# A change to a kernel

A Trainium2 kernel in raw Bass. Each change is traced through the code before it is run; then its result is given, and at the end why.

## The inputs

From the reference program:

~~~python
D_MODEL = 1024
BATCH = 1
SEQ = 512
DEPTH = 1
DEC_BATCH = 8
DEC_SEQ = 8
PAST_LEN = 2048
PAGE_SIZE = 128
CONV_DIM = 512
CONV_WIDTH = 31
N_HEADS = 8
QK_NOPE = 64
QK_ROPE = 32
QK_HEAD = QK_NOPE + QK_ROPE
V_HEAD = 64
Q_LORA = 384
KV_LORA = 256
ROPE_BASE = 10000.0
SCALE = QK_HEAD ** -0.5
Q_BLOCK = 128
D_FF = 2816
EPS = 1e-6
IN_SPLITS = (2 * CONV_DIM,
             2 * CONV_DIM + Q_LORA,
             2 * CONV_DIM + Q_LORA + KV_LORA,
             2 * CONV_DIM + Q_LORA + KV_LORA + QK_ROPE,
             2 * CONV_DIM + Q_LORA + KV_LORA + QK_ROPE + D_MODEL)
IN_COLS = 2 * CONV_DIM + Q_LORA + KV_LORA + QK_ROPE + 2 * D_MODEL
kernel_name = 'macaron_conv_mla_gated_hybrid_step'
~~~

The reference program's inputs, by name, type and shape:

~~~text
x_prompt: float32 [1, 512, 1024]
x_sample: float32 [8, 8, 1024]
cache_ckv: float32 [1, 160, 128, 256]
cache_kpe: float32 [1, 160, 128, 32]
state_conv: float32 [1, 8, 30, 512]
page_table: int32 [8, 16]
norm_ffn1: float32 [1, 1024]
ffn1_w_gu: float32 [1, 1024, 5632]
ffn1_w_down: float32 [1, 2816, 1024]
norm_mix: float32 [1, 1024]
w_in: float32 [1, 1024, 3744]
conv_w: float32 [1, 31, 512]
conv_b: float32 [1, 512]
conv_ln_g: float32 [1, 512]
conv_ln_b: float32 [1, 512]
w_conv_out: float32 [1, 512, 1024]
q_a_norm: float32 [1, 384]
w_uq: float32 [1, 384, 768]
kv_a_norm: float32 [1, 256]
w_uk: float32 [1, 256, 8, 64]
w_uv: float32 [1, 256, 8, 64]
q_head_norm: float32 [1, 96]
k_head_norm: float32 [1, 96]
w_attn_out: float32 [1, 512, 1024]
w_out: float32 [1, 1024, 1024]
norm_ffn2: float32 [1, 1024]
ffn2_w_gu: float32 [1, 1024, 5632]
ffn2_w_down: float32 [1, 2816, 1024]
~~~

## The kernel

This version passes the check below. Parts that the changes do not touch are left out, as marked.

~~~python
from contextlib import ExitStack
import numpy as np
import concourse.bass as bass
from concourse import mybir
F32 = mybir.dt.float32
F32R = mybir.dt.float32r
I32 = mybir.dt.int32
ALU = mybir.AluOpType
ACT = mybir.ActivationFunctionType
AX = mybir.AxisListType.X
ds = bass.ds
P = 128
D = 1024
KD = D // P
TP, NS, DS_ = 512, 8, 8
TS = NS * DS_
T = TP + TS
HALF = T // 2
PT_TILES = TP // P
NT = PT_TILES + 1
DFF = 2816
FT = DFF // P
DK = FT // 2
C = 512
CT = C // P
W = 31
PRE = W - 1
H, DN, DR, DV = 8, 64, 32, 64
DH = DN + DR
QL, KL = 384, 256
LAT = QL + KL + DR
LATC = -(-LAT // P)
PAST, PAGE = 2048, 128
NP = PAST // PAGE
SCALE = float(DH) ** -0.5
EPS = 1e-6
MASKED = -1e30
EXT_S = PRE + TP
# ... lines 39 to 44 stand in the diff
CONVW = NG
NCOL = NG + CT * W
def constants():
    pos = np.concatenate([np.arange(TP), PAST + np.tile(np.arange(DS_), NS)]).astype(np.float32)
    inv = np.float32(10000.0) ** (-np.arange(0, DR, 2, dtype=np.float32) / np.float32(DR))
    ang = (pos[:, None] * inv[None, :].astype(np.float32)).astype(np.float32).astype(np.float64)
    rope = np.zeros((2, NT * P, DR // 2), np.float32)
    rope[0, :T], rope[1, :T] = np.cos(ang), np.sin(ang)
    rope = np.ascontiguousarray(rope.reshape(2, NT, P, DR // 2).transpose(2, 0, 1, 3))
    ident = np.eye(P, dtype=np.float32)
# ... lines 55 to 57 left out
    new = np.where((tok // DS_ == seq) & (tok % DS_ <= qq), 0.0, MASKED).astype(np.float32)
    return {"ident": ident, "causal": causal, "rope": rope, "new_mask": new}
def layer(nc, x_prompt, x_sample, cache_ckv, cache_kpe, state_conv, page_table, w, const, out):
    ctx = ExitStack()
    with ctx:
        lo_end = nc.sbuf_base
        cursor = [-(-lo_end // 64) * 64]
        def here(nbytes):
            at = cursor[0]
            cursor[0] += -(-nbytes // 32) * 32
            return at
        def place(name, shape, dt, at):
            return nc.alloc_sbuf_tensor_at(name, shape, dt, offset=at)
        def keep(name, shape, dt):
            return place(name, shape, dt, here(4 * int(np.prod(shape[1:]))))
        def sem(name):
            return ctx.enter_context(nc.semaphore(name))
        xT = keep("xT", [P, KD, T], F32)
        ring_at = here(RAWS * DK * P * 4)
        w_rawbuf = place("w_rawbuf", [P, RAWS, DK * P], F32, ring_at)
        w_lobuf = place("w_lobuf", [P, RAWS, DK * P], F32R, ring_at)
        hi_at = cursor[0]
        w_hibuf = keep("w_hibuf", [P, HIS, DK * P], F32R)
        ident = keep("ident", [P, P], F32)
# ... lines 82 to 84 left out
        cols = keep("cols", [P, NCOL], F32)
        rstd_at = cursor[0]
        rstd = keep("rstd", [P, T], F32)
        sumsq_at = cursor[0]
        sumsq = keep("sumsq", [P, T], F32)
        sq = keep("sq", [P, 2, T], F32)
# ... lines 91 to 96 left out
        A0 = cursor[0]
        room = nc.sbuf_usable_end - A0
        XB = 4 * KD * T
# ... lines 100 to 110 left out
        S2 = S1 + 2 * XB + 4 * CT * T
# ... lines 112 to 114 left out
        LAT_AT = S2 + 4 * CT * EXT + 4 * LATC * T
        S3 = LAT_AT + 4 * NT * LAT
        w_uk = place("w_uk", [P, KL // P, H * DN], F32, S3)
        w_uv = place("w_uv", [P, KL // P, H * DV], F32, S3 + 4096)
# ... lines 119 to 131 left out
        cT = place("cT", [P, KL // P, T], F32, S2 + 15104)
        c_new = place("c_new", [TS, KL], F32, kvg_at)
        head_ss = place("head_ss", [P, 2, NT, H], F32, S2 + 22048)
        new_mask = place("new_mask", [TS, NS, DS_], F32, S2 + 22400)
        qT = place("qT", [DH, TP], F32, S2 + 22656)
        kT = place("kT", [DH, TP], F32, S2 + 24704)
        den_inv = place("den_inv", [P, PT_TILES], F32, S2 + 27264)
        gk = place("gk", [P, DH], F32, S2 + 26880)
        prob = place("prob", [P, PT_TILES, TP], F32, LAT_AT)
        probT = place("probT", [P, 10, P], F32, LAT_AT + 8192)
        lat_ss = place("lat_ss", [P, 2, NT], F32, S2 + 26752)
        small = place("small", [P, 3, PT_TILES], F32, S2 + 26816)
        q_new = place("q_new", [TS, H, DH], F32, A0 + 16384)
        rope_rep = place("rope_rep", [TS, H, 4, DR], F32, A0 + 19456)
        qT_new = place("qT_new", [DN, H, TS], F32, A0 + 23552)
# ... lines 147 to 159 stand in the diff
        top = place("top", [HQ, 1], F32, A0 + 33216)
        mx = place("mx", [P, HQ], F32, A0 + 33248)
        kpe_nat = place("kpe_nat", [P, 2, NP, DR], F32, S3)
# ... lines 163 to 169 stand in the diff
        pages = place("pages", [1, NS * NP], I32, tb_at)
        ln_acc = place("ln_acc", [P, T], F32, S2)
        ln_stat = place("ln_stat", [P, T], F32, S2 + 4 * T)
        ln_tmp = place("ln_tmp", [P, 2, T], F32, S2 + 8 * T)
        m_hi = place("m_hi", [P, KD, T], F32R, A0)
        m_lo = place("m_lo", [P, KD, T], F32R, A0 + XB)
        oT_hi = place("oT_hi", [P, CT, T], F32R, S2)
        oT_lo = place("oT_lo", [P, CT, T], F32R, S2 + XB // 2)
        y_hi = place("y_hi", [P, CT, T], F32R, S2 + XB)
# ... lines 179 to 187 left out
        ps = ctx.enter_context(nc.psum_tensor("ps", [P, 8, 512], F32))
# ... lines 189 to 193 left out
        const_in = sem("const_in")
        x_in = sem("x_in")
        w_in_sem = [sem(f"w_arrived{r}") for r in range(RAWS)]
        w_hi_done, w_lo_done, w_used = sem("w_hi_done"), sem("w_lo_done"), sem("w_used")
        tr_done = sem("tr_done")
        unit_read = sem("unit_read")
        ones_done = sem("ones_done")
        x_done = sem("x_done")
        sq_done, acc_done = sem("sq_done"), sem("acc_done")
        xh_done, xl_done = sem("xh_done"), sem("xl_done")
        stat_done, var_done, inv_done, rstd_done = (sem(n) for n in ("stat_done", "var_done", "inv_done", "rstd_done"))
        silu_done, a_done, ah_done, al_done = (sem(n) for n in ("silu_done", "a_done", "ah_done", "al_done"))
        glu_sig, gate_sig = sem("glu_sig"), sem("gate_sig")
        conv_p_step, conv_s_step = sem("conv_p_step"), sem("conv_s_step")
        small_in, uq_in, late_in = sem("small_in"), sem("uq_in"), sem("late_in")
        filled = sem("filled")
        dve_step = sem("dve_step")
        act_step = sem("act_step")
        pool_step = sem("pool_step")
        ss_done, lat_inv, lat_root, lat_norm, kpe_done = (sem(n) for n in ("ss_done", "lat_inv", "lat_root", "lat_norm", "kpe_done"))
        q_roped, head_sq, head_red, q_gained, k_full, head_inv, head_root = (sem(n) for n in (
            "q_roped", "head_sq", "head_red", "q_gained", "k_full", "head_inv", "head_root"))
        ln_sum, ln_centred, ln_sq, ln_sumsq, ln_inv, ln_root, ln_done, ln_mm = (sem(n) for n in (
            "ln_sum", "ln_centred", "ln_sq", "ln_sumsq", "ln_inv", "ln_root", "ln_done", "ln_mm"))
        masked, maxed, den_done = sem("masked"), sem("maxed"), sem("den_done")
        prep_q, prep_tr, prep_copied, prep_mm, prep_lat, ready_new, uk_split, loop_free = (sem(n) for n in (
            "prep_q", "prep_tr", "prep_copied", "prep_mm", "prep_lat", "ready_new", "uk_split", "loop_free"))
        ukT_done, pages_in = sem("ukT_done"), sem("pages_in")
# ... lines 222 to 228 stand in the diff
                             "max_mm", "shifted", "p_done", "p_summed", "pages_used", "lat_mm", "lat_scaled", "lat_tr", "lat_read"))
        soft_step = sem("soft_step")
        o_new_mm, oT_tr, oT_h, yh_done, yl_done, mh_done, ml_done, m_sum = (sem(n) for n in (
            "o_new_mm", "oT_tr", "oT_h", "yh_done", "yl_done", "mh_done", "ml_done", "m_sum"))
        new_stored = sem("new_stored")
        y_act, out_tr, out_read = sem("y_act"), sem("out_tr"), sem("out_read")
        rows_done = sem("rows_done")
        staged, head_tr, qT_done, kT_done, score_done, bias_done, exp_done, prob_tr, probT_done, pv_done, o_done = (sem(n) for n in (
            "staged", "head_tr", "qT_done", "kT_done", "score_done", "bias_done", "exp_done", "prob_tr", "probT_done", "pv_done", "o_done"))
        state_in, ext_done, stored = (sem(n) for n in ("state_in", "ext_done", "stored"))
# ... lines 239 to 267 left out
        def load_chunk(sp, n, r, src, k0, k1, col, width, wait=True):
# ... lines 269 to 272 left out
            for a, b in ((k0, mid), (mid, k1)):
                sp.dma_start(dst[:, a - k0:b - k0, :], src[:, a:b, ds(col, width)]).then_inc(w_in_sem[r], 16)
        def arrived(n, r):
            return 32 * (n // RAWS + 1) if isinstance(n, int) else (n - r) * (32 // RAWS) + 32
        def split_hi(act, n, r, size, free=True):
# ... lines 278 to 280 left out
            act.activation(w_hibuf[:, r % HIS, 0:size], w_rawbuf[:, r, 0:size], ACT.Copy).then_inc(w_hi_done, 1)
        def split_lo(pool, n, r, size):
            pool.wait_ge(w_hi_done, n + 1)
            pool.tensor_tensor(w_lobuf[:, r, 0:size], w_rawbuf[:, r, 0:size],
                               w_hibuf[:, r % HIS, 0:size].bitcast(F32), ALU.subtract).then_inc(w_lo_done, 1)
        def product(pe, r, s, kts, hi, lo, width=P, w0=0, first=True, last=True, wait_k=None):
            for i, k in enumerate(kts):
# ... lines 288 to 292 left out
                for j, (a, b) in enumerate(((wh, hi), (wh, lo), (wl, hi))):
                    for h in range(2):
                        mm = pe.matmul(ps[0:width, 2 * s + h, 0:HALF], a, b[:, k, h * HALF:(h + 1) * HALF],
                                       start=first and i == 0 and j == 0,
                                       stop=last and i == len(kts) - 1 and j == 2)
            return mm
        def sequences(eng, seq):
            seq(0, 0, 1, False, True)
            with eng.Fori(0, NS // 2 - 1) as i:
# ... lines 302 to 313 stand in the diff
            def load_up(wv, n0, j, jmod, wait=True):
                for g in range(2):
                    r = (n0 + 2 * jmod + g) % RAWS
                    load_chunk(sp, j * 2 + (n0 + g), r, wv, 0, KD, j * P + g * DFF, P, wait)
            def load_down(wd, n0, t, tmod):
                for g in range(2):
                    r = (n0 + 2 * tmod + g) % RAWS
                    load_chunk(sp, t * 2 + (n0 + g), r, wd, g * DK, (g + 1) * DK, t * P, P)
# ... lines 322 to 350 left out
            sp.dma_start(w_uk[:, :, :], w["w_uk"][0].rearrange("(k p) h d -> p k (h d)", p=P)).then_inc(small_in, 16)
            sp.dma_start(w_uv[:, :, :], w["w_uv"][0].rearrange("(k p) h d -> p k (h d)", p=P)).then_inc(small_in, 16)
# ... lines 353 to 359 left out
            for s in range(NS):
                sp.dma_start(out["conv_s"][0, s, PRE - DS_:PRE, :], u_rows[s * DS_:(s + 1) * DS_, 1, :]).then_inc(stored, 16)
            sp.dma_start(out["conv_s"][0, :, 0:PRE - DS_, :], state_conv[0, :, DS_:PRE, :]).then_inc(stored, 16)
# ... lines 363 to 368 left out
            sp.dma_start(gk[:, :], w["k_head_norm"][0:1, :].broadcast_to([P, DH])).then_inc(late_in, 16)
            sp.dma_start(new_mask[:, :, :], const["new_mask"]).then_inc(late_in, 16)
# ... lines 371 to 374 left out
            sp.dma_start(out["kpe_p"][0, 0].rearrange("(i p) c -> p i c", p=P), lat[:, 0:PT_TILES, QL + KL:LAT]).then_inc(stored, 16)
            sp.dma_start(out["ckv_s"][0].rearrange("s t c -> (s t) c"), lat[0:TS, PT_TILES, QL:QL + KL]).then_inc(stored, 16)
            sp.dma_start(out["kpe_s"][0].rearrange("s t c -> (s t) c"), lat[0:TS, PT_TILES, QL + KL:LAT]).then_inc(stored, 16)
# ... lines 378 to 380 left out
            def load_page(src, dst, s, b, t):
                page = sp.value_load(pages[0:1, ds(s * NP + t, 1)], min_val=0, max_val=cache_ckv.shape[1] - 1)
                sp.dma_start(dst[:, b, t, :], src[0, ds(page, 1), :, :].rearrange("a p c -> (a p) c")).then_inc(page_in[b][t // 4], 16)
# ... lines 384 to 395 left out
            sp.wait_ge(uk_split, 1)
# ... lines 397 to 403 left out
            sp.wait_ge(page_mm, NS * NP)
# ... lines 405 to 417 left out
            for half in range(2):
                sp.wait_ge(out_read, 4 * (half + 1))
# ... lines 420 to 424 left out
        def _(pool):
# ... lines 426 to 445 left out
            def link(ins):
                steps[0] += 1
                ins.then_inc(pool_step, 1)
                pool.wait_ge(pool_step, steps[0])
# ... lines 450 to 497 left out
        def _(act):
# ... lines 499 to 572 left out
            def gate(g, q0=q_gate):
                act.wait_ge(unit_read, g + (q0 + 1))
                act.activation(gates[:, ds(g, 1), :], gates[:, ds(g, 1), :], ACT.Sigmoid).then_inc(gate_sig, 1)
# ... lines 576 to 584 left out
            def link(ins):
                steps[0] += 1
                ins.then_inc(act_step, 1)
                act.wait_ge(act_step, steps[0])
# ... lines 589 to 618 left out
            act.activation(head_ss[:, :, :, :], head_ss[:, :, :, :], ACT.Sqrt).then_inc(head_root, 1)
# ... lines 620 to 633 left out
            def q_copy(h):
# ... lines 635 to 637 left out
                act.activation(qT[:, :], ps[0:DH, 0, :], ACT.Copy).then_inc(qT_done, 1)
# ... lines 639 to 644 left out
            with act.Fori(1, H - 2) as h:
                q_copy(h + 2)
                pT_copy(h)
                exps(h + 1)
            pT_copy(H - 2)
            exps(H - 1)
# ... lines 651 to 659 stand in the diff
                act.wait_ge(ct_tr, n + 1)
                act.activation(cT_hi[:, b, :], ps[:, b, :], ACT.Copy).then_inc(ct_hi, 1)
# ... lines 662 to 669 stand in the diff
                act.activation(s_buf[0:TS, b, NP, :], s_buf[0:TS, b, NP, :], ACT.Exp, scale=SCALE).then_inc(p_done, 1)
# ... lines 671 to 699 stand in the diff
            for c in range(CT):
                act.wait_ge(ln_centred, c + 1)
                if c >= 2:
                    act.wait_ge(ln_sumsq, c - 1)
                act.activation(ln_tmp[:, c % 2, :], y[:, c, :], ACT.Square).then_inc(ln_sq, 1)
            next(tail)
            def y_silu(c):
                act.wait_ge(ln_done, c + 1)
                act.activation(y[:, c, :], y[:, c, :], ACT.Silu, scale=cols[:, G_LG + c:G_LG + c + 1], bias=cols[:, G_LB + c:G_LB + c + 1])\
# ... lines 709 to 713 left out
            act.wait_ge(lat_read, NS)
            act.wait_ge(y_act, CT)
            for c in range(CT):
                act.activation(y_hi[:, c, :], y[:, c, :], ACT.Copy).then_inc(yh_done, 1)
            for c in range(CT):
# ... lines 719 to 721 left out
                act.activation(oT_hi[:, c, TP:T], ps[:, 2 * s + 1, 0:TS], ACT.Copy).then_inc(oT_h, 1)
# ... lines 723 to 726 left out
            for t in range(KD):
                next_hi(n_merge + t + 2)
                act.wait_ge(m_sum, t + 1)
                act.activation(m_hi[:, t, :], ta[:, :], ACT.Copy).then_inc(mh_done, 1)
# ... lines 731 to 739 left out
        def _(pe):
# ... lines 741 to 757 left out
            def chunk(n, r, q, s, kts, hi, lo, width=P, first=True, last=True, wait_k=None, after_x=None):
# ... lines 759 to 763 left out
                product(pe, r, s, kts, hi, lo, width=width, first=first, last=last, wait_k=wait_k)\
                    .then_inc(w_used, 1)
            def sums(v):
                pe.wait_ge(acc_done, KD * (v + 1))
                pe.wait_ge(ones_done, 1)
                for b in range(3):
                    mm = pe.matmul(stat[:, b, :], ones[:, :], sumsq[:, b * (T // 3):(b + 1) * (T // 3)], start=True, stop=True)
                mm.then_inc(stat_done, 1)
# ... lines 772 to 782 left out
            def ffn(f, v, n_up, q_up, n_down, x_hi, x_lo, a_hi, a_lo):
# ... lines 784 to 791 left out
                with pe.Fori(0, KD // 4) as i:
                    for c in range(4):
                        for g in range(2):
                            n = n_down + 2 * c + g
                            pe.wait_ge(al_done, FT * f + 1 + (FT - 1 if g else DK))
# ... lines 797 to 852 left out
            for i in range(NT):
# ... lines 854 to 857 left out
                for b in range(2):
                    for k in range(QL // P):
                        mm = pe.matmul(ps[0:n, 2 * s + b, 0:QL], qaT[k][:, i * P:i * P + n], w_uq[:, k, b * QL:(b + 1) * QL],
                                       start=k == 0, stop=k == QL // P - 1)
                mm.then_inc(rows_done, 1)
                s = (q + 1) % 4
                pe.wait_ge(unit_read, q - 2)
                for b, wt in enumerate((w_uk, w_uv)[0:1 if i == PT_TILES else 2]):
                    for k in range(KL // P):
                        mm = pe.matmul(ps[0:n, 2 * s + b, :], cT[:, k, i * P:i * P + n], wt[:, k, :], start=k == 0, stop=k == 1)
                mm.then_inc(rows_done, 1)
            def column_sums(q):
                for b in range(2):
                    mm = pe.matmul(ps[:, 2 * (q - q_mean) + b, 0:HALF], ones[:, :], ln_acc[:, b * HALF:(b + 1) * HALF], start=True, stop=True)
                mm.then_inc(ln_mm, 1)
# ... lines 873 to 888 left out
            def values(h, ahead=True):
# ... lines 890 to 904 left out
                for g, (b0, b1, _) in enumerate(GROUPS):
                    pe.wait_ge(probT_done, h * 3 + (g + 1))
                    for b in range(b0, b1):
                        i, k = blocks[b]
                        mm = pe.matmul(ps[:, 0, i * DV:(i + 1) * DV], probT[:, b, :], v_nat[:, k, ds(h * DV, DV)], start=k == 0, stop=k == i)
                mm.then_inc(pv_done, 1)
# ... lines 911 to 931 left out
            for h in range(H):
                for k in range(2):
                    c = h * KL + k * P
                    tr = pe.transpose(ps[0:DN, 4 + c // 512, c % 512:c % 512 + P], w_uk[:, k, h * DN:(h + 1) * DN], ident[:, :])
            tr.then_inc(prep_tr, 1)
            pe.transpose(ps[0:DR, 2, 0:TS], k_nat[0:TS, PT_TILES, 0, DN:DH], ident[0:TS, 0:TS]).then_inc(prep_tr, 1)
            pe.wait_ge(prep_copied, 1)
            pe.wait_ge(ukT_done, 1)
            for k in range(2):
                for h in range(H):
                    mm = pe.matmul(ps[:, 3 * k, h * TS:(h + 1) * TS], w_ukT[:, h, k * P:(k + 1) * P], qT_new[:, h, :], start=True, stop=True)
            mm.then_inc(prep_mm, 1)
# ... lines 944 to 951 stand in the diff
                if pp % 2 == 0:
                    pe.wait_ge(page_in[b][pp // 2], uses * 128)
                if not (isinstance(s, int) and s == 0 and pp < 2):
                    pe.wait_ge(ct_lo, n - 1)
                for u in range(2):
                    for k in range(2):
                        c = (2 * u + k) * P
                        tr = pe.transpose(ps[:, pp % 2, c:c + P], c_nat[:, b, 2 * pp + u, k * P:(k + 1) * P], ident[:, :])
                tr.then_inc(ct_tr, 1)
            def soft_pe(r, b):
                pe.wait_ge(const_in, 13 * 16)
                pe.wait_ge(max_done, r + 1)
                pe.transpose(ps[0:HQ, 7, 0:P], mx[:, :], ident[:, :]).then_inc(max_tr, 1)
                yield
                pe.wait_ge(diag_done, r + 1)
                pe.matmul(ps[:, 7, 0:HQ], ones[0:HQ, :], diag[:, :], start=True, stop=True).then_inc(max_mm, 1)
                yield
                pe.wait_ge(p_done, r + 1)
                for t in range(NP):
                    mm = pe.matmul(ps[0:HQ, 7, 0:KL], s_buf[:, b, t, :], c_nat[:, b, t, :], start=t == 0, stop=False)
                    if t % 4 == 3:
                        mm.then_inc(pages_used, 1)
                pe.matmul(ps[0:HQ, 7, 0:KL], s_buf[0:TS, b, NP, :], c_new[:, :], start=False, stop=False)
                pe.wait_ge(p_summed, r + 1)
                pe.matmul(ps[0:HQ, 7, KL:KL + 1], den_sum[:, :], ones[:, 0:1], start=False, stop=False)
                pe.matmul(ps[0:HQ, 7, KL:KL + 1], s_buf[0:TS, b, NP, :], ones[0:TS, 0:1], start=False, stop=True).then_inc(lat_mm, 1)
                yield
                pe.wait_ge(const_in, 13 * 16)
                pe.wait_ge(lat_scaled, r + 1)
                for k in range(2):
                    tr = pe.transpose(ps[:, 7, k * HQ:(k + 1) * HQ], o_lat[:, k * P:(k + 1) * P], ident[0:HQ, 0:HQ])
# ... lines 983 to 992 stand in the diff
                    g = pp // 2
                    if pp + 1 < NP // 2:
# ... lines 995 to 1037 stand in the diff
            tail = soft_pe(NS - 1, 1)
            pe.wait_ge(ln_sum, CT - 1)
            column_sums(q_mean)
            next(tail)
            next(tail)
            pe.wait_ge(ln_sumsq, CT)
            column_sums(q_var)
            next(tail)
            next(tail)
# ... lines 1047 to 1053 stand in the diff
            for c in range(CT):
                s = (q_o + c) % 4
                for i in range(NT):
                    n = P if i < PT_TILES else TS
                    c0 = (i % PT_TILES) * P
                    tr = pe.transpose(ps[:, 2 * s + i // PT_TILES, c0:c0 + n], o_nat[0:n, i, c * P:(c + 1) * P], ident[0:n, 0:n])
                tr.then_inc(oT_tr, 1)
            for t in range(KD):
                n = n_merge + t
                pe.wait_ge(w_lo_done, n + 1)
                for g, (a, b) in enumerate(((y_hi, y_lo), (oT_hi, oT_lo))):
# ... lines 1065 to 1068 left out
                    mm = product(pe, n % RAWS, q % 4, range(CT), a, b, w0=g * CT)
                mm.then_inc(w_used, 1)
# ... lines 1071 to 1085 left out
        def _(dve):
            dve.wait_ge(tr_done, 1)
            dve.tensor_copy(cols[:, :], ps[:, 7, 0:NCOL]).then_inc(unit_read, 4)
            dve.memset(tb[:, :], 0.0).then_inc(al_done, 1)
            def x_low(v, t, c, gain, hi, lo):
                dve.wait_ge(xh_done, t + (KD * v + 1))
                dve.scalar_tensor_tensor(lo[:, ds(t, 1), :], xT[:, ds(t, 1), :], cols[:, ds(t + gain, 1)],
                                         hi[:, ds(t, 1), :].bitcast(F32), op0=ALU.mult, op1=ALU.subtract).then_inc(xl_done, 1)
                dve.wait_ge(sq_done, t + (KD * v + 1))
                if isinstance(t, int) and t == 0:
                    dve.tensor_copy(sumsq[:, :], sq[:, 0, :]).then_inc(acc_done, 1)
                else:
                    dve.wait_ge(acc_done, t + KD * v)
                    dve.tensor_tensor(sumsq[:, :], sumsq[:, :], sq[:, c % 2, :], ALU.add).then_inc(acc_done, 1)
# ... lines 1100 to 1106 left out
            for t in range(KD):
                dve.wait_ge(tr_done, t + 2)
                dve.tensor_copy(xT[:, t, 0:TP], ps[:, 2 * (t % 4), :])
                dve.tensor_copy(xT[:, t, TP:T], ps[:, 2 * (t % 4) + 1, 0:TS]).then_inc(x_done, 1)
# ... lines 1111 to 1116 left out
            def hidden(f, n0, q0, j, jmod, a_hi, a_lo):
# ... lines 1118 to 1125 left out
                dve.tensor_tensor(tb[:, :], tb[:, :], ta[:, :], ALU.mult).then_inc(a_done, 1)
# ... lines 1127 to 1135 left out
            def residual(n, t, s, scale):
                dve.wait_ge(w_used, n + 1)
                x2 = halves(xT[:, t, :])
                dve.scalar_tensor_tensor(x2, unit(s), scale, x2, op0=ALU.mult, op1=ALU.add).then_inc(x_done, 1)
# ... lines 1140 to 1206 left out
            def link(ins):
                steps[0] += 1
                ins.then_inc(dve_step, 1)
                dve.wait_ge(dve_step, steps[0])
# ... lines 1211 to 1245 left out
            for i in range(NT):
# ... lines 1247 to 1252 left out
                dve.tensor_copy(cT[:, 1, i * P:i * P + n], ps[:, 2 * s + 1, 0:n]).then_inc(unit_read, 1)
            for c in range(4):
                early_gate(KD + 4 + c, q_gate3 + c, 1)
            for i in range(NT):
# ... lines 1257 to 1264 left out
                rotate(qr[:, :, DN:DN + R2], qr[:, :, DN + R2:DH], cs[0], cs[1], tmp).then_inc(q_roped, 1)
# ... lines 1266 to 1269 left out
                dve.tensor_copy(k_nat[0:n, i, :, 0:DN], ps[0:n, 2 * s, :].rearrange("p (h d) -> p h d", d=DN)).then_inc(unit_read, 1)
# ... lines 1271 to 1278 left out
            dve.reciprocal(head_ss[:, :, :, :], head_ss[:, :, :, :]).then_inc(head_inv, 1)
            def stage(h):
                for m, (dst, src) in enumerate(((q_head, q_nat), (k_head, k_nat))):
                    inv = head_ss[:, m, 0:PT_TILES, ds(h, 1)].broadcast_to([P, PT_TILES, DH])
                    ins = dve.tensor_tensor(dst[:, :, :], src[:, 0:PT_TILES, ds(h, 1), :].rearrange("p i h d -> p i (h d)"), inv, ALU.mult)
                ins.then_inc(staged, 1)
# ... lines 1285 to 1289 left out
            def maxima(h):
                for i in range(PT_TILES):
                    dve.wait_ge(score_done, h * PT_TILES + (i + 1))
                    blk = ps[:, 2 + i, i * P:(i + 1) * P]
                    dve.tensor_tensor(blk, blk, causal[:, :], ALU.add).then_inc(masked, 1)
                for i in range(PT_TILES):
                    dve.wait_ge(masked, h * PT_TILES + (i + 1))
                    dve.tensor_reduce(small[:, 0, i:i + 1], ps[:, 2 + i, 0:(i + 1) * P], AX, ALU.max).then_inc(maxed, 1)
                dve.wait_ge(maxed, h * PT_TILES + PT_TILES)
                dve.tensor_scalar(small[:, 1, :], small[:, 0, :], -SCALE, None, ALU.mult).then_inc(bias_done, 1)
# ... lines 1300 to 1304 left out
            def outputs(h):
# ... lines 1306 to 1309 left out
                dve.tensor_tensor(dst, src, den_inv[:, :, None].broadcast_to([P, PT_TILES, DV]), ALU.mult).then_inc(o_done, 1)
# ... lines 1311 to 1339 left out
            dve.tensor_copy(rope_rep[:, :, :, :], q_new[:, :, None, DN:DH].broadcast_to([TS, H, 4, DR])).then_inc(prep_q, 1)
            dve.wait_ge(prep_tr, 1)
            dve.tensor_copy(qT_new[:, :, :].rearrange("p h t -> p (h t)"), ps[0:DN, 0, :]).then_inc(prep_copied, 1)
            dve.wait_ge(filled, 4)
            for j in range(4):
                rows = slice(j * DR, (j + 1) * DR)
                cp = dve.tensor_copy(q_pe[rows, :, j, :].rearrange("p s (h q) -> p h s q", q=DS_),
                                     ps[rows, 1, :].rearrange("p (h s q) -> p h s q", h=H, s=NS))
            cp.then_inc(prep_copied, 1)
# ... lines 1349 to 1369 stand in the diff
            SOFT = 5
            def soft_dve(r, b):
                def own(ins, k):
                    ins.then_inc(soft_step, 1)
                    dve.wait_ge(soft_step, r * SOFT + k)
                dve.wait_ge(kpe_sq, r + 1)
                dve.tensor_reduce(kpe_ss[:, :], ta[:, 0:NP * DR].rearrange("p (t d) -> p t d", d=DR), AX, ALU.add).then_inc(kpe_red, 1)
                dve.wait_ge(kpe_red, r + 1)
                dve.wait_ge(page_red, (r + 1) * NP)
                own(dve.tensor_tensor(k_inv[:, :, :], page_ss[:, :, :], kpe_ss[:, :, None].broadcast_to([P, NP, H]), ALU.add), 1)
                own(dve.tensor_scalar(k_inv[:, :, :], k_inv[:, :, :], 1.0 / DH, EPS, ALU.mult, ALU.add), 2)
                dve.reciprocal(k_inv[:, :, :], k_inv[:, :, :]).then_inc(kinv_done, 1)
                yield
                dve.wait_ge(kroot_done, r + 1)
                dve.wait_ge(scores_read, (r + 1) * 4)
                sv = s_buf[:, b, 0:NP, :].rearrange("p t (h q) -> p (t h) q", q=DS_)
                own(dve.tensor_tensor(sv, sv, k_inv[:, :, :].rearrange("p t h -> p (t h)")[:, :, None].broadcast_to([P, NP * H, DS_]), ALU.mult), 3)
                dve.wait_ge(new_copied, r + 1)
                dve.tensor_reduce(mx[:, :], s_buf[:, b, :, :].rearrange("p t n -> p n t"), AX, ALU.max).then_inc(max_done, 1)
                yield
                dve.wait_ge(max_tr, r + 1)
                own(dve.tensor_reduce(top[:, :], ps[0:HQ, 7, 0:P], AX, ALU.max), 4)
                dve.tensor_scalar(diag[:, :], ident[0:HQ, 0:HQ], top[:, :], None, ALU.mult).then_inc(diag_done, 1)
                yield
                dve.wait_ge(max_mm, r + 1)
                m = ps[:, 7, None, 0:HQ]
                dve.tensor_tensor(s_buf[:, b, 0:NP, :], s_buf[:, b, 0:NP, :], m.broadcast_to([P, NP, HQ]), ALU.subtract)
                dve.tensor_tensor(s_buf[0:TS, b, NP, :], s_buf[0:TS, b, NP, :], ps[0:TS, 7, 0:HQ], ALU.subtract).then_inc(shifted, 1)
                yield
                dve.wait_ge(p_done, r + 1)
                dve.tensor_reduce(den_sum[:, :], s_buf[:, b, 0:NP, :].rearrange("p t n -> p n t"), AX, ALU.add).then_inc(p_summed, 1)
                yield
                dve.wait_ge(lat_mm, r + 1)
                own(dve.reciprocal(inv_den[:, :], ps[0:HQ, 7, KL:KL + 1]), 5)
# ... lines 1404 to 1410 stand in the diff
                    dve.wait_ge(conv_p_step, CT * W)
                    dve.wait_ge(conv_s_step, CT * W)
                else:
                    dve.wait_ge(ln_sum, c - 1)
                dve.tensor_tensor(ln_acc[:, :], y[:, 0, :] if c == 1 else ln_acc[:, :], y[:, c, :], ALU.add).then_inc(ln_sum, 1)
            EARLY = W - 4 * (NS - 2)
            def dve_seq(s, b, uses, prev, nxt):
# ... lines 1418 to 1420 left out
                for pp in range(NP // 2):
                    if pp + 1 < NP // 2 or nxt:
                        pages_lo(s * (NP // 2) + (pp + 1), (pp + 1) % 2)
                    if pp == 4 and nxt:
                        queries_lo(s + 1, 1 - b)
                    if isinstance(s, int) and s == 0:
                        if pp < EARLY:
                            late_taps(pp)
                    elif not nxt and pp % 2:
                        if pp < 2 * CT - 2:
                            channel_sum(pp // 2 + 1)
                    elif nxt and pp % 2 == 0:
                        late_taps(s * 4 + (EARLY - 4 + pp // 2))
                    for u in range(2):
                        t = 2 * pp + u
                        dve.wait_ge(page_sq, s * NP + (t + 1))
# ... lines 1437 to 1444 stand in the diff
            sequences(dve, dve_seq)
            tail = soft_dve(NS - 1, 1)
            next(tail)
            dve.wait_ge(ln_mm, 1)
            dve.tensor_scalar(halves(ln_stat[:, :]), unit(0), 1.0 / C, None, ALU.mult).then_inc(unit_read, 1)
            next(tail)
            dve.wait_ge(unit_read, q_mean + 1)
            for c in range(CT):
                dve.tensor_tensor(y[:, c, :], y[:, c, :], ln_stat[:, :], ALU.subtract).then_inc(ln_centred, 1)
# ... lines 1454 to 1456 left out
            for c in range(1, CT):
                dve.wait_ge(ln_sq, c + 1)
                dve.wait_ge(ln_sumsq, c)
                dve.tensor_tensor(ln_acc[:, :], ln_acc[:, :], ln_tmp[:, c % 2, :], ALU.add).then_inc(ln_sumsq, 1)
            next(tail)
            dve.wait_ge(ln_mm, 2)
            dve.tensor_scalar(halves(ln_stat[:, :]), unit(1), 1.0 / C, EPS, ALU.mult, ALU.add).then_inc(unit_read, 1)
# ... lines 1464 to 1467 left out
            for c in range(CT):
                dve.tensor_tensor(y[:, c, :], y[:, c, :], ln_stat[:, :], ALU.mult).then_inc(ln_done, 1)
# ... lines 1470 to 1474 left out
            for c in range(CT):
                dve.wait_ge(yh_done, c + 1)
                dve.tensor_tensor(y_lo[:, c, :], y[:, c, :], y_hi[:, c, :].bitcast(F32), ALU.subtract).then_inc(yl_done, 1)
            for c in range(CT):
# ... lines 1479 to 1481 left out
                dve.tensor_tensor(oT_lo[:, c, TP:T], ps[:, 2 * s + 1, 0:TS], oT_hi[:, c, TP:T].bitcast(F32), ALU.subtract).then_inc(unit_read, 1)
            for t in range(KD):
# ... lines 1484 to 1487 left out
                dve.tensor_tensor(halves(ta[:, :]), unit(q % 4), halves(gates[:, t, :]), ALU.mult).then_inc(unit_read, 1)
                dve.tensor_tensor(halves(tb[:, :]), unit((q + 1) % 4), halves(gates[:, KD + t, :]), ALU.mult).then_inc(unit_read, 1)
                dve.wait_ge(unit_read, q + 2)
                dve.tensor_tensor(ta[:, :], ta[:, :], tb[:, :], ALU.add).then_inc(m_sum, 1)
                dve.wait_ge(mh_done, t + 1)
                dve.tensor_tensor(m_lo[:, t, :], ta[:, :], m_hi[:, t, :].bitcast(F32), ALU.subtract).then_inc(ml_done, 1)
# ... lines 1494 to 1525 left out
~~~

## The check

Each version is built for the chip and then run in the instruction-level simulator with its race detector on. The run must end, and the outputs must be finite and agree with the reference within bounds. A version can fail by a data race, a semaphore race, a deadlock, NaN or inf, wrong values, a read of memory that it has not written, or a refusal by the build. The simulator fills memory that was never written with NaN and refuses most reads of bytes that still belong to an earlier tile. The race detector takes semaphore waits and drains, with what follows from them, as order. Queue order serves between TensorE's matmuls and transposes, except in the row-tile case below; on another engine it does not order a compute instruction's write after an earlier compute instruction's read, whatever the distance. It also counts as data races, when nothing orders them, two engines on one PSUM bank and 32-partition quadrant, reads included; two matmuls from different row tiles of one tiling mode into one bank and quadrant; and two Pool instructions in which different Q7 cores both read or both write the same 16 partitions, the cores being counted from each operand's start partition. A wait on an engine's compute instruction covers its earlier compute instructions. Most reads of SBUF or PSUM bytes last written under another tensor's name are refused, padding included.

## Change 1, to the kernel above

~~~diff
--- before.py
+++ after.py
@@ -39,6 +39,9 @@
 SEG = PRE + DS_
 EXT = EXT_S + NS * SEG
 HQ = H * DS_
+HH = H // 2
+KN, SQ = HH * DN, HH * DS_
+KQ = KN + SQ
 RAWS, HIS = 4, 2
 G_FFN1, G_MIX, G_FFN2, G_CB, G_LG, G_LB, G_QA = 0, 8, 16, 24, 28, 32, 36
 NG = G_QA + QL // P
@@ -147,13 +150,15 @@
         kpeT_new = place("kpeT_new", [DR, TS], F32, A0 + 25600)
         w_ukT = place("w_ukT", [DN, H, KL], F32, S2 + 22656)
         q_pe = place("q_pe", [P, NS, 4, HQ], F32, ring_at)
-        q_lat = place("q_lat", [P, KL // P, H, NS, DS_], F32, hi_at + 4 * DK * P)
+        q_lat = place("q_lat", [P, KL // P, NS, H, DS_], F32, hi_at + 4 * DK * P)
         s_buf = place("s_buf", [P, 2, NP + 1, HQ], F32, S2 + 4 * CT * EXT)
         cT_hi = place("cT_hi", [P, 2, 2 * KL], F32R, S2 + 22656)
         cT_lo = place("cT_lo", [P, 2, 2 * KL], F32R, S2 + 26752)
-        uk_hi = place("uk_hi", [P, KL // P, H * DN], F32R, S2 + 30848)
-        uk_lo = place("uk_lo", [P, KL // P, H * DN], F32R, S2 + 34944)
-        q_parts = place("q_parts", [P, 2, KL // P, 2, HQ], F32R, A0 + 33504)
+        kq_hi = place("kq_hi", [P, KL // P, 2, SQ + KN + SQ], F32R, S2 + 30848)
+        kq_lo = [place(f"kq_lo{k}", [P, 2, SQ + KN + SQ], F32R, at) for k, at in enumerate((S2 + 35968, ring_at + 8192))]
+        o_all = [place(f"o_all{k}", [P, H, NS, DS_], F32, at) for k, at in enumerate((A0 + 33504, S2 + 38528))]
+        assert S2 + 38528 + 4 * H * TS <= S3
+        assert S2 + 35968 + 8 * (SQ + KN + SQ) <= S3 and 8192 + 8 * (SQ + KN + SQ) <= 2 * 4 * DK * P
         c_nat = place("c_nat", [P, 2, NP, KL], F32, A0)
         diag = place("diag", [HQ, HQ], F32, A0 + 32896)
         kpe_ss = place("kpe_ss", [P, NP], F32, A0 + 33152)
@@ -163,7 +168,7 @@
         kpeT = place("kpeT", [P, 2, P], F32, rstd_at)
         page_ss = place("page_ss", [P, NP, H], F32, rstd_at + 1024)
         k_inv = place("k_inv", [P, NP, H], F32, rstd_at + 1536)
-        s_new = place("s_new", [TS, H, NS, DS_], F32, sumsq_at)
+        s_new = place("s_new", [TS, NS, H, DS_], F32, sumsq_at)
         o_lat = place("o_lat", [HQ, KL], F32, A0 + 35552)
         den_sum = place("den_sum", [P, HQ], F32, A0 + 36576)
         inv_den = place("inv_den", [HQ, 1], F32, A0 + 36832)
@@ -222,7 +227,7 @@
         page_in = [[sem(f"page_in{b}{g}") for g in range(NP // 4)] for b in range(2)]
         ct_tr, ct_hi, ct_lo = sem("ct_tr"), sem("ct_hi"), sem("ct_lo")
         page_mm, page_sq, page_red = (sem(n) for n in ("page_mm", "page_sq", "page_red"))
-        pe_tr, pe_copied, scores_read = (sem(n) for n in ("pe_tr", "pe_copied", "scores_read"))
+        pe_tr, pe_copied, pe_scored, scores_copied, scores_read = (sem(n) for n in ("pe_tr", "pe_copied", "pe_scored", "scores_copied", "scores_read"))
         q_hi_done, q_split = sem("q_hi_done"), sem("q_split")
         kpe_sq, kpe_red, kinv_done, kroot_done, new_copied, max_done, max_tr, diag_done, max_mm, shifted, p_done, p_summed, pages_used, lat_mm, lat_scaled, lat_tr, lat_read = (
             sem(n) for n in ("kpe_sq", "kpe_red", "kinv_done", "kroot_done", "new_copied", "max_done", "max_tr", "diag_done",
@@ -302,12 +307,17 @@
                 seq(i * 2 + 1, 1, i + 1, True, True)
                 seq(i * 2 + 2, 0, i + 2, True, True)
             seq(NS - 1, 1, NS // 2, True, False)
-        def k_bank(b, t):
-            return 2 + (t + b) % 3
+        PEB = 6
+        def page_banks(t):
+            return 2 + 2 * (t % 2)
+        def k_cols(b):
+            return slice(SQ, KQ) if b == 0 else slice(0, KN)
+        def s_cols(b):
+            return slice(0, SQ) if b == 0 else slice(KN, KQ)
+        def q_cols_of(b):
+            return slice(0, SQ) if b == 0 else slice(SQ + KN, KQ + SQ)
         def queries(s):
-            return q_lat[:, :, :, ds(s, 1), :].rearrange("p k h s q -> p k h (s q)")
-        def q_part(b, m):
-            return q_parts[:, b, :, m, :].rearrange("p k (h q) -> p k h q", q=DS_)
+            return q_lat[:, :, ds(s, 1), :, :].rearrange("p k s h q -> p k (s h q)")
         @block.sync
         def _(sp):
             wv = wview("ffn1_w_gu")
@@ -651,9 +661,9 @@
             pT_copy(H - 1)
             act.wait_ge(prep_tr, 2)
             act.activation(w_ukT[:, :, :].rearrange("p h c -> p (h c)"), ps[0:DN, 4:8, :].rearrange("p b n -> p (b n)"), ACT.Copy).then_inc(ukT_done, 1)
-            act.activation(uk_hi[:, :, :], w_uk[:, :, :], ACT.Copy).then_inc(q_hi_done, 1)
+            act.activation(kq_hi[:, :, :, SQ:KQ], w_uk[:, :, :].rearrange("p k (g c) -> p k g c", g=2), ACT.Copy).then_inc(q_hi_done, 1)
             def queries_hi(s, b):
-                act.activation(q_part(b, 0), queries(s), ACT.Copy).then_inc(q_hi_done, 1)
+                act.activation(kq_hi[:, :, :, q_cols_of(b)], queries(s).rearrange("p k (g c) -> p k g c", g=2), ACT.Copy).then_inc(q_hi_done, 1)
             act.wait_ge(prep_lat, 1)
             queries_hi(0, 0)
             def pages_hi(n, b):
@@ -662,8 +672,7 @@
             def soft_act(r, b):
                 act.wait_ge(kinv_done, r + 1)
                 act.activation(k_inv[:, :, :], k_inv[:, :, :], ACT.Sqrt).then_inc(kroot_done, 1)
-                act.activation(s_buf[0:TS, b, NP, :].rearrange("p (h q) -> p h q", q=DS_),
-                               s_new[:, :, ds(r, 1), :].rearrange("p h s q -> p h (s q)"), ACT.Copy).then_inc(new_copied, 1)
+                act.activation(s_buf[0:TS, b, NP, :], s_new[:, ds(r, 1), :, :].rearrange("p s h q -> p (s h q)"), ACT.Copy).then_inc(new_copied, 1)
                 yield
                 act.wait_ge(shifted, r + 1)
                 act.activation(s_buf[:, b, 0:NP, :], s_buf[:, b, 0:NP, :], ACT.Exp, scale=SCALE)
@@ -671,29 +680,29 @@
                 yield
             def kpe_copy(s, g):
                 act.wait_ge(pe_tr, s * 4 + (g + 1))
-                act.activation(kpeT[:, g % 2, :], ps[:, 5 + g % 2, 0:P], ACT.Copy).then_inc(pe_copied, 1)
+                if not (isinstance(s, int) and s == 0 and g < 2):
+                    act.wait_ge(pe_scored, s * 4 + (g - 1))
+                act.activation(kpeT[:, g % 2, :], ps[:, PEB, 4 * HQ:4 * HQ + P], ACT.Copy).then_inc(pe_copied, 1)
             def act_seq(s, b, uses, prev, nxt):
                 soft = soft_act(s - 1, 1 - b) if prev else None
                 for pp in range(NP // 2):
                     if pp + 1 < NP // 2 or nxt:
                         pages_hi(s * (NP // 2) + (pp + 1), (pp + 1) % 2)
-                    if pp % 2:
-                        if pp + 1 < NP // 2:
-                            kpe_copy(s, pp // 2 + 1)
-                        elif nxt:
-                            kpe_copy(s + 1, 0)
                     if pp == 4 and nxt:
                         queries_hi(s + 1, 1 - b)
                     for u in range(2):
                         t = 2 * pp + u
+                        n = page_banks(t)
                         act.wait_ge(page_mm, s * NP + (t + 1))
+                        act.activation(s_buf[:, b, t, :].rearrange("p (g c) -> p g c", g=2), ps[:, n:n + 2, s_cols(b)], ACT.Copy).then_inc(scores_copied, 1)
                         if not (isinstance(s, int) and s == 0 and t < 2):
                             act.wait_ge(page_red, s * NP + (t - 1))
-                        act.activation(sq[:, u, 0:H * DN], ps[:, k_bank(b, t), :], ACT.Square).then_inc(page_sq, 1)
+                        act.activation(sq[:, u, 0:H * DN].rearrange("p (g c) -> p g c", g=2), ps[:, n:n + 2, k_cols(b)], ACT.Square).then_inc(page_sq, 1)
+                        if t % 4 == 0:
+                            kpe_copy(s, t // 4)
                     if prev and pp in (0, 3):
                         next(soft)
             pages_hi(0, 0)
-            kpe_copy(0, 0)
             sequences(act, act_seq)
             tail = soft_act(NS - 1, 1)
             next(tail)
@@ -944,8 +953,8 @@
             pe.wait_ge(prep_copied, 3)
             pe.wait_ge(prep_lat, 1)
             for k in range(2):
-                pe.matmul(ps[0:TS, 1, :], cT[:, k, TP:T], q_lat[:, k].rearrange("p h s q -> p (h s q)"), start=k == 0, stop=False)
-            pe.matmul(ps[0:TS, 1, :], kpeT_new[:, :], q_pe[0:DR, :, 0, :].rearrange("p s (h q) -> p h s q", q=DS_), start=False, stop=True)\
+                pe.matmul(ps[0:TS, 1, :], cT[:, k, TP:T], q_lat[:, k].rearrange("p s h q -> p (s h q)"), start=k == 0, stop=False)
+            pe.matmul(ps[0:TS, 1, :], kpeT_new[:, :], q_pe[0:DR, :, 0, :], start=False, stop=True)\
                 .then_inc(prep_mm, 1)
             def transpose_pair(s, b, uses, pp):
                 n = s * (NP // 2) + pp
@@ -983,10 +992,14 @@
                 tr.then_inc(lat_tr, 1)
                 yield
             def kpe_transpose(s, b, g):
-                if not (isinstance(s, int) and s == 0 and g < 2):
-                    pe.wait_ge(scores_read, s * 4 + (g - 1))
-                pe.transpose(ps[:, 5 + g % 2, 0:P], kpe_nat[:, b, 4 * g:4 * g + 4, :].rearrange("p t d -> p (t d)"), ident[:, :])\
+                if not (isinstance(s, int) and s == 0 and g == 0):
+                    pe.wait_ge(scores_read, s * 4 + g)
+                pe.transpose(ps[:, PEB, 4 * HQ:4 * HQ + P], kpe_nat[:, b, 4 * g:4 * g + 4, :].rearrange("p t d -> p (t d)"), ident[:, :])\
                     .then_inc(pe_tr, 1)
+            def kpe_scores(s, g):
+                pe.wait_ge(pe_copied, s * 4 + (g + 1))
+                pe.matmul(ps[:, PEB, 0:4 * HQ], kpeT[:, g % 2, :], q_pe[:, ds(s, 1), :, :].rearrange("p s j n -> p (s j n)"), start=True, stop=True)\
+                    .then_inc(pe_scored, 1)
             def pe_seq(s, b, uses, prev, nxt):
                 soft = soft_pe(s - 1, 1 - b) if prev else None
                 for pp in range(NP // 2):
@@ -995,43 +1008,32 @@
                         transpose_pair(s, b, uses, pp + 1)
                     elif nxt:
                         transpose_pair(s + 1, 1 - b, uses + b, 0)
-                    if pp % 2:
-                        if pp + 1 < NP // 2:
-                            kpe_transpose(s, b, g + 1)
-                        elif nxt:
-                            kpe_transpose(s + 1, 1 - b, 0)
                     if prev and pp in (2, 3, 5, 7):
                         next(soft)
-                    bank = 5 + g % 2
-                    if pp % 2 == 0:
-                        pe.wait_ge(pe_copied, s * 4 + (g + 1))
                     for u in range(2):
                         t = 2 * pp + u
                         if u == 0:
                             pe.wait_ge(ct_lo, s * (NP // 2) + (pp + 1))
                         if t == 0:
                             pe.wait_ge(q_split, s + 1)
-                        if not (isinstance(s, int) and s == 0 and t < 3):
-                            pe.wait_ge(page_sq, s * NP + (t - (1 if b == 0 and t < 2 else 2)))
+                        if not (isinstance(s, int) and s == 0 and t < 2):
+                            pe.wait_ge(page_sq, s * NP + (t - 1))
+                        cols = slice(SQ * b, SQ * b + KQ)
                         for k in range(2):
                             c = (2 * u + k) * P
                             hi, lo = cT_hi[:, pp % 2, c:c + P], cT_lo[:, pp % 2, c:c + P]
-                            c = (t % 4) * 2 * HQ
-                            for j, (a, m) in enumerate(((hi, uk_hi), (hi, uk_lo), (lo, uk_hi))):
-                                if j == 0:
-                                    pe.matmul(ps[:, bank, c:c + 2 * HQ], a, q_parts[:, b, k].rearrange("p m n -> p (m n)"),
-                                              start=t % 4 == 0 and k == 0, stop=False)
-                                elif j == 2:
-                                    pe.matmul(ps[:, bank, c:c + HQ], a, q_parts[:, b, k, 0], start=False, stop=False)
-                                if t % 4 == 3 and k == 1 and j == 2:
-                                    pe.matmul(ps[:, bank, :].rearrange("p (j m n) -> p j m n", j=4, m=2)[:, :, 0, :], kpeT[:, g % 2, :],
-                                              q_pe[:, ds(s, 1), :, :].rearrange("p s j n -> p (s j) n"), start=False, stop=True)
-                                mm = pe.matmul(ps[:, k_bank(b, t), :], a, m[:, k, :], start=k == 0 and j == 0, stop=k == 1 and j == 2)
+                            for j, (a, m) in enumerate(((hi, kq_hi[:, k]), (hi, kq_lo[k]), (lo, kq_hi[:, k]))):
+                                for half in range(2):
+                                    mm = pe.matmul(ps[:, page_banks(t) + half, 0:KQ], a, m[:, half, cols],
+                                                   start=k == 0 and j == 0, stop=k == 1 and j == 2)
                         mm.then_inc(page_mm, 1)
+                        if t % 4 == 0:
+                            kpe_transpose(s, b, g)
+                        elif t % 4 == 2:
+                            kpe_scores(s, g)
             pe.wait_ge(ready_new, 1)
             pe.wait_ge(loop_free, 1)
             transpose_pair(0, 0, 1, 0)
-            kpe_transpose(0, 0, 0)
             sequences(pe, pe_seq)
             pe.wait_ge(page_sq, NS * NP)
             pe.wait_ge(scores_read, NS * NP // 4)
@@ -1047,7 +1049,7 @@
             pe.wait_ge(lat_read, NS)
             for h in range(H):
                 for k in range(2):
-                    mm = pe.matmul(ps[0:TS, 6, h * DV:(h + 1) * DV], q_lat[:, k, h].rearrange("p s q -> p (s q)"), w_uv[:, k, h * DV:(h + 1) * DV],
+                    mm = pe.matmul(ps[0:TS, 6, h * DV:(h + 1) * DV], o_all[k][:, h].rearrange("p s q -> p (s q)"), w_uv[:, k, h * DV:(h + 1) * DV],
                                    start=k == 0, stop=k == 1)
             mm.then_inc(o_new_mm, 1)
             pe.wait_ge(new_stored, 1)
@@ -1349,21 +1351,27 @@
             dve.wait_ge(prep_tr, 3)
             dve.tensor_copy(kpeT_new[:, :], ps[0:DR, 2, 0:TS]).then_inc(prep_copied, 1)
             dve.wait_ge(q_hi_done, 1)
-            dve.tensor_tensor(uk_lo[:, :, :], w_uk[:, :, :], uk_hi[:, :, :].bitcast(F32), ALU.subtract).then_inc(uk_split, 1)
+            for k in range(2):
+                uk = w_uk[:, k].rearrange("p (g c) -> p g c", g=2)
+                ins = dve.tensor_tensor(kq_lo[k][:, :, SQ:KQ], uk, kq_hi[:, k, :, SQ:KQ].bitcast(F32), ALU.subtract)
+            ins.then_inc(uk_split, 1)
             dve.wait_ge(prep_mm, 1)
-            dve.tensor_copy(q_lat[:, 0].rearrange("p h s q -> p (h s q)"), ps[:, 0, :])
-            dve.tensor_copy(q_lat[:, 1].rearrange("p h s q -> p (h s q)"), ps[:, 3, :]).then_inc(prep_lat, 1)
+            for k in range(2):
+                ins = dve.tensor_copy(q_lat[:, k].rearrange("p s h q -> p h s q"), ps[:, 3 * k, :].rearrange("p (h s q) -> p h s q", h=H, s=NS))
+            ins.then_inc(prep_lat, 1)
             def queries_lo(s, b):
                 dve.wait_ge(q_hi_done, s + 2)
-                dve.tensor_tensor(q_part(b, 1), queries(s), q_part(b, 0).bitcast(F32), ALU.subtract).then_inc(q_split, 1)
+                for k in range(2):
+                    q = q_lat[:, k, ds(s, 1), :, :].rearrange("p s (g h) q -> p g (s h q)", g=2)
+                    ins = dve.tensor_tensor(kq_lo[k][:, :, q_cols_of(b)], q, kq_hi[:, k, :, q_cols_of(b)].bitcast(F32), ALU.subtract)
+                ins.then_inc(q_split, 1)
             dve.wait_ge(prep_lat, 1)
             queries_lo(0, 0)
             dve.wait_ge(prep_mm, 2)
-            new = s_new[:, :, :, :].rearrange("p h s q -> p h (s q)")
-            link(dve.tensor_tensor(new, ps[0:TS, 1, :].rearrange("p (h t) -> p h t", h=H),
-                                   head_ss[0:TS, 1, PT_TILES, :, None].broadcast_to([TS, H, TS]), ALU.mult))
-            msk = new_mask[:, :, :].rearrange("p s q -> p (s q)")
-            dve.tensor_tensor(new, new, msk[:, None, :].broadcast_to([TS, H, TS]), ALU.add).then_inc(ready_new, 1)
+            new = s_new[:, :, :, :]
+            link(dve.tensor_tensor(new, ps[0:TS, 1, :].rearrange("p (s h q) -> p s h q", h=H, q=DS_),
+                                   head_ss[0:TS, 1, PT_TILES, None, :, None].broadcast_to([TS, NS, H, DS_]), ALU.mult))
+            dve.tensor_tensor(new, new, new_mask[:, :, None, :].broadcast_to([TS, NS, H, DS_]), ALU.add).then_inc(ready_new, 1)
             def pages_lo(n, b):
                 dve.wait_ge(ct_hi, n + 1)
                 dve.tensor_tensor(cT_lo[:, b, :], ps[:, b, :], cT_hi[:, b, :].bitcast(F32), ALU.subtract).then_inc(ct_lo, 1)
@@ -1404,7 +1412,10 @@
                 dve.tensor_scalar(o_lat[:, :], ps[0:HQ, 7, 0:KL], inv_den[:, :], None, ALU.mult).then_inc(lat_scaled, 1)
                 yield
                 dve.wait_ge(lat_tr, r + 1)
-                dve.tensor_copy(queries(r), ps[:, 7, 0:2 * HQ].rearrange("p (k h q) -> p k h q", k=2, h=H)).then_inc(lat_read, 1)
+                for k in range(2):
+                    ins = dve.tensor_copy(o_all[k][:, :, ds(r, 1), :].rearrange("p h s q -> p h (s q)"),
+                                          ps[:, 7, k * HQ:(k + 1) * HQ].rearrange("p (h q) -> p h q", h=H))
+                ins.then_inc(lat_read, 1)
                 yield
             def channel_sum(c):
                 if c == 1:
@@ -1437,8 +1448,10 @@
                         dve.tensor_reduce(page_ss[:, t, :], sq[:, u, 0:H * DN].rearrange("p (h d) -> p h d", d=DN), AX, ALU.add).then_inc(page_red, 1)
                     if pp % 2:
                         g = pp // 2
-                        parts = ps[:, 5 + g % 2, :].rearrange("p (t m n) -> p t n m", t=4, m=2)
-                        dve.tensor_reduce(s_buf[:, b, 4 * g:4 * g + 4, :], parts, AX, ALU.add).then_inc(scores_read, 1)
+                        dve.wait_ge(pe_scored, s * 4 + (g + 1))
+                        dve.wait_ge(scores_copied, s * NP + 4 * (g + 1))
+                        sv = s_buf[:, b, 4 * g:4 * g + 4, :]
+                        dve.tensor_tensor(sv, ps[:, PEB, 0:4 * HQ].rearrange("p (t n) -> p t n", t=4), sv, ALU.add).then_inc(scores_read, 1)
                     if prev and pp in (0, 1, 2, 3, 5, 7):
                         next(soft)
             pages_lo(0, 0)
~~~

### Trace

1. Hunks in order.
   - New constants: HH=4, KN=256, SQ=32, KQ=288.
   - Buffers: q_lat becomes [k, s, h, q]. uk_hi, uk_lo and q_parts give way to kq_hi, two kq_lo and two o_all. s_new becomes [s, h, q].
   - Semaphores pe_scored and scores_copied are added.
   - Helpers: PEB=6, page_banks, k_cols, s_cols, q_cols_of.
   - ACT: key and query splits go into kq_hi. Scores are copied from PSUM to s_buf, Square reads two banks, and kpe_copy moves to t%4==0.
   - PE: prep matmuls use the new order, kpe_transpose moves after page t%4==0, kpe_scores is added after t%4==2, and page matmuls become two halves of 288 columns. o_new_mm reads o_all.
   - DVE: split and copy forms change, scores_read becomes PSUM plus s_buf, and lat_read writes o_all.

2. Bytes.
   - EXT = 542+304 = 846, so 4·CT·EXT = 13536. LATC = 6 gives 13824, so LAT_AT = S2+27360. lat is 13440, so S3 = S2+40800.
   - kq_hi is 5120 bytes, S2+30848 to 35968. kq_lo0 is 2560, to 38528. o_all1 is 2048, to 40576, below S3.
   - o_all0 runs A0+33504 to 35552, where o_lat starts.
   - kq_lo1 is ring_at+8192 to 10752, after the 8192 bytes of q_pe and inside two slots (11264).
   Both asserts hold and no live neighbours touch.

3. Do older users of those bytes conflict?
   - prob (S2+27360 to 35552) and probT (35552 to 40672) lie under kq_hi, kq_lo0 and o_all1. ACT writes kq_hi after `act.wait_ge(prep_tr, 2)`, a PE increment later than the attention matmuls. DVE writes kq_lo after prep_tr 3.
   - lat tile 4 is read by the stored DMAs under o_all1, but probT already covered those bytes up to 40672, and o_all1 comes far later. The DMA waits themselves are in left-out lines.
   - kq_lo1 lies in slot 1. Its old PE readers precede prep_tr, and q_pe already holds part of slot 1. The SP line `sp.wait_ge(page_mm, NS * NP)` follows the last read; the loads around it are left out.

4. Is every column written before it is read? PE reads `slice(SQ * b, SQ * b + KQ)`: 0:288 for b=0, 32:320 for b=1.
   - Keys fill 32:288. Queries fill 0:32 for b=0 and 288:320 for b=1.
   - In PSUM, b=0 then has scores at 0:32 and keys at 32:288; b=1 has keys at 0:256 and scores at 256:288. This agrees with s_cols and k_cols.
   - Half g holds heads 4g to 4g+3 for both, so `(g c)` restores h-major order in s_buf and in sq.
   - PE waits q_split s+1, whose DVE producer waited q_hi_done s+2; these cover the earlier key splits too.

5. Overwriting queries: at pp=4 of s, ACT writes the columns of 1-b. Sequence s reads only the other 288 columns. Sequence s-1, the last reader, is behind page_mm s·16+8. DVE's lo write waits on that ACT write, so the order carries over.

6. Page banks: t even uses 2,3 and t odd 4,5. PE at t waits `page_sq, s * NP + (t - 1)`, meaning squares through t-2. At s=1, t=0 that is 15, page 14 in banks 2,3; at t=1, 16, page 15 in banks 4,5. The score copy precedes Square on ACT, and a wait on an engine's compute instruction covers its earlier compute instructions. Each half is its own bank with its own start, so one group's start does not clear the other's bits. 288 fp32 fit one bank.

7. Bank 6 (256:384 transpose, 0:256 scores).
   - The transpose of g waits scores_read s·4+g, so DVE has finished the previous group. ACT reads after pe_tr. PE's kpe_scores waits pe_copied s·4+g+1. DVE reads after pe_scored s·4+g+1. No two engines are there unordered.
   - At s=0, g=0 the wait is skipped, but ACT's old read of banks 4–7 is behind ukT_done.
   - kpeT[g%2] is rewritten only after pe_scored s·4+g-1, which is group g-2.
   - The last kpe_scores is issued at t=14, before page 15, so page_mm 128 also protects q_pe.

8. Is kpe_nat present at the transpose? transpose_pair for pp=2g, issued a pair earlier, waits `page_in[b][pp // 2], uses * 128`. With g=0 it is issued by the previous sequence, or before the loop. A removed prefetch leaves pe_tr counts at four a sequence.

9. Cycle check, s=0. PE: page 0, transpose 0, page 1, pair 2 (ct_lo 1), page 2 (page_sq 1), kpe_scores 0 (pe_copied 1). ACT issues kpe_copy 0 after Square 0, needing only the transpose that follows page 0. DVE at the end of pp=1 needs pe_scored 1 and scores_copied 4; both come from pages 0–3. PE then needs scores_read 1 after page 4, and page 4 does not gate that DVE add. No cycle.

10. Middle trip with soft. soft_dve has seven yields and the loop resumes six times; lines 1418 to 1420 are left out. A seventh resume at the start would put p_summed at pp=3, before PE's wait at pp=5.
    - At pp=1 DVE does scores_read, then waits max_tr, which PE issues at the start of pp=2 before transposing group 1.
    - At pp=3 DVE needs pe_scored for t=6, then p_done from ACT's end of pp=3, which needs shifted from pp=2.
    - At pp=7 PE issues lat_tr first, then page 14 and its kpe_scores, then DVE reads. Nothing circles.

11. s_buf now has ACT as its first writer. Buffer b was last read two sequences back by PE's value matmuls and by DVE's den_sum; PE waited p_summed, and ACT's page_mm wait is later on PE. DVE's add waits scores_copied s·16+4(g+1), takes one PSUM input and one SBUF input, and is [P,4,64] on all sides. The cT bytes beneath were read by PE before page 0.

12. Layouts. The prep copy permutes ps `(h s q)` into q_lat [s,h,q]. The s_new product uses q_lat and `q_pe[0:DR, :, 0, :]`, both (s,h,q), and the broadcasts give [TS,8,8,8]. s_buf's row is (h q). o_all is [h,s,q], so `o_all[k][:, h]` gives 64 contiguous tokens. All eight are written by lat_read 8, which PE awaits. o_all0 meets m_lo only after merge products that PE issues later.

13. Is a rearrange refused? queries_lo uses `"p s (g h) q -> p g (s h q)"`, with s of size 1 and step 64 over a run of 32. The elements are right; merging a size-1 dim of foreign step is the builder's matter and no printed line decides it. The other merges are contiguous. The local `cols` in pe_seq hides the SBUF name only inside that function.

14. Weighing: values keep the three split products, and the rope scores are added once. No fault was found. The riskiest new access is bank 6, shared by PE, ACT and DVE; `pe.wait_ge(scores_read, s * 4 + g)` closes it together with the pe_copied and pe_scored waits. What remains is the size-1 merge and the left-out ring loads. The forecast is that the version passes.

Verdict before the run: it passes the check (chance of passing: 83 in 100).

### Result

The version passed the check. It also gave the right result on a Trainium2 chip.

## Why change 1 passed

A near version failed with a data race:

~~~text
PsumBankConflict: PSUM bank conflict (core 0): PE WRITE(ps) and the earlier DVE READ(ps) both use PSUM bank 6, partitions 0-31, and nothing orders them: the earlier instruction is DVE instruction #583 and engine PE is only synchronized with DVE instructions through #577.
Prior Instruction I-11473 : DVE TensorCopy wait:S[pe_scored]>=1 out=[dt.float32@s_buf_111_set:[[2176, 128], [1, 256]]] in=[dt.float32@ps_set+3072:[[4096, 128], [1, 256]]]  update:S[pe_read]++1
[cut]
~~~

From that version to this one (the hunks that bear on the fault; 4 others are left out):

~~~diff
--- before.py
+++ after.py
@@ -997,11 +994,9 @@
             def kpe_transpose(s, b, g):
                 if not (isinstance(s, int) and s == 0 and g == 0):
-                    pe.wait_ge(pe_copied, s * 4 + g)
+                    pe.wait_ge(scores_read, s * 4 + g)
                 pe.transpose(ps[:, PEB, 4 * HQ:4 * HQ + P], kpe_nat[:, b, 4 * g:4 * g + 4, :].rearrange("p t d -> p (t d)"), ident[:, :])\
                     .then_inc(pe_tr, 1)
             def kpe_scores(s, g):
                 pe.wait_ge(pe_copied, s * 4 + (g + 1))
-                if not (isinstance(s, int) and s == 0 and g == 0):
-                    pe.wait_ge(pe_read, s * 4 + g)
                 pe.matmul(ps[:, PEB, 0:4 * HQ], kpeT[:, g % 2, :], q_pe[:, ds(s, 1), :, :].rearrange("p s j n -> p (s j n)"), start=True, stop=True)\
                     .then_inc(pe_scored, 1)
@@ -1014,9 +1009,4 @@
                     elif nxt:
                         transpose_pair(s + 1, 1 - b, uses + b, 0)
-                    if pp % 2:
-                        if pp + 1 < NP // 2:
-                            kpe_transpose(s, b, g + 1)
-                        elif nxt:
-                            kpe_transpose(s + 1, 1 - b, 0)
                     if prev and pp in (2, 3, 5, 7):
                         next(soft)
@@ -1039,17 +1028,14 @@
                                                    start=k == 0 and j == 0, stop=k == 1 and j == 2)
                         mm.then_inc(page_mm, 1)
-                    if pp % 2:
-                        if pp + 1 < NP // 2:
-                            kpe_scores(s, g + 1)
-                        elif nxt:
-                            kpe_scores(s + 1, 0)
+                        if t % 4 == 0:
+                            kpe_transpose(s, b, g)
+                        elif t % 4 == 2:
+                            kpe_scores(s, g)
             pe.wait_ge(ready_new, 1)
             pe.wait_ge(loop_free, 1)
             transpose_pair(0, 0, 1, 0)
-            kpe_transpose(0, 0, 0)
-            kpe_scores(0, 0)
             sequences(pe, pe_seq)
             pe.wait_ge(page_sq, NS * NP)
-            pe.wait_ge(scores_read, NS * NP)
+            pe.wait_ge(scores_read, NS * NP // 4)
             tail = soft_pe(NS - 1, 1)
             pe.wait_ge(ln_sum, CT - 1)
@@ -1457,17 +1443,14 @@
                     elif nxt and pp % 2 == 0:
                         late_taps(s * 4 + (EARLY - 4 + pp // 2))
-                    if pp % 2 == 0:
+                    for u in range(2):
+                        t = 2 * pp + u
+                        dve.wait_ge(page_sq, s * NP + (t + 1))
+                        dve.tensor_reduce(page_ss[:, t, :], sq[:, u, 0:H * DN].rearrange("p (h d) -> p h d", d=DN), AX, ALU.add).then_inc(page_red, 1)
+                    if pp % 2:
                         g = pp // 2
                         dve.wait_ge(pe_scored, s * 4 + (g + 1))
-                        dve.tensor_copy(s_buf[:, b, 4 * g:4 * g + 4, :], ps[:, PEB, 0:4 * HQ].rearrange("p (t n) -> p t n", t=4)).then_inc(pe_read, 1)
-                        dve.wait_ge(pe_read, s * 4 + (g + 1))
-                    for u in range(2):
-                        t = 2 * pp + u
-                        n = page_banks(t)
-                        sv = s_buf[:, b, t, :].rearrange("p (g c) -> p g c", g=2)
-                        dve.wait_ge(page_mm, s * NP + (t + 1))
-                        dve.tensor_tensor(sv, ps[:, n:n + 2, s_cols(b)], sv, ALU.add).then_inc(scores_read, 1)
-                        dve.wait_ge(page_sq, s * NP + (t + 1))
-                        dve.tensor_reduce(page_ss[:, t, :], sq[:, u, 0:H * DN].rearrange("p (h d) -> p h d", d=DN), AX, ALU.add).then_inc(page_red, 1)
+                        dve.wait_ge(scores_copied, s * NP + 4 * (g + 1))
+                        sv = s_buf[:, b, 4 * g:4 * g + 4, :]
+                        dve.tensor_tensor(sv, ps[:, PEB, 0:4 * HQ].rearrange("p (t n) -> p t n", t=4), sv, ALU.add).then_inc(scores_read, 1)
                     if prev and pp in (0, 1, 2, 3, 5, 7):
                         next(soft)
~~~

The riskiest spot is PSUM bank 6. PE writes the kpe transpose (columns 256 to 383) and the scores (0 to 255) there, ACT reads the former and DVE the latter. The rule is from the skill's PSUM page and the message: two engines on one bank and quadrant need an order even at disjoint columns.

`pe.wait_ge(scores_read, s * 4 + g)` supplies it before `pe.transpose(ps[:, PEB, 4 * HQ:4 * HQ + P], ...`. Group g's transpose starts only after DVE has added group g-1. `pe_copied` then orders ACT's read before the scores matmul, and `pe_scored` orders that matmul before DVE's read.

The near version waited `pe.wait_ge(pe_copied, s * 4 + g)` there, which covers ACT's copy but not DVE's read. The message names I-11473, the DVE copy of 256 columns behind `pe_scored` >= 1: group 0 of sequence 0. The PE instruction is not printed; on the printed lines it can only be group 1's transpose, issued at the start of pp=1, since the group 1 scores matmul did wait `pe_read` 1. PE knew DVE through #577, short of #583.

The `scores_read` wait gives the order. Moving the transpose after page 4 is what lets that wait be met: group 0's add waits for the score copies of pages 0 to 3, and PE issues pages 2 and 3 only after the start of pp=1, so the wait at the old place would deadlock.

The trace in hindsight. Step 7 decided it, naming the order among PE, ACT and DVE in bank 6; step 14 ranked that access first.

Step 11 is false in "was last read two sequences back". Buffer b holds sequence s-2, but `soft_pe(s - 1, 1 - b)` runs one sequence late, so its readers ran inside sequence s-1, one back. The closing waits still hold.

The pass settles the size-1 merge in step 13: the builder accepted it. Steps 3 and 10 rested partly on left-out lines (the older readers and stored DMAs; lines 1418 to 1420), as step 3's loads did; the pass bears out the result without showing those lines.

To carry over. When a change puts two uses of different engines into one PSUM bank, check before each TensorE write there that its wait covers the last read by every other engine, not only the reader of the columns being rewritten.
